# A change to a kernel

A Trainium2 kernel in raw Bass. Each change is traced through the code before it is run; then its result is given, and at the end why.

## The inputs

From the reference program:

~~~python
D_MODEL = 1024
BATCH = 1
SEQ = 512
DEPTH = 2
D_FF = 4 * D_MODEL
NORM_EPS = 1e-6
N_EVEN = (DEPTH + 1) // 2
N_ODD = DEPTH // 2
GDN_HEADS = 8
GDN_HEAD_DIM = 64
GDN_WIDTH = GDN_HEADS * GDN_HEAD_DIM
GDN_CONV = 4
GDN_CHUNK = 64
SC_WIDTH = D_MODEL - GDN_WIDTH
SC_CONV = 3
EVEN_IN = 4 * GDN_WIDTH + 2 * GDN_HEADS + 3 * SC_WIDTH
NSA_HEADS = 16
NSA_HEAD_DIM = D_MODEL // NSA_HEADS
NSA_KV_GROUPS = 4
NSA_HPG = NSA_HEADS // NSA_KV_GROUPS
NSA_KV_WIDTH = NSA_KV_GROUPS * NSA_HEAD_DIM
CMP_BLOCK = 32
CMP_STRIDE = 16
CMP_HIDDEN = 256
SEL_BLOCK = 64
N_SELECT = 16
WINDOW = 512
Q_BLOCK = 128
ODD_IN = NSA_HEADS * NSA_HEAD_DIM + 6 * NSA_KV_WIDTH + 3 * NSA_HEADS
ROPE_THETA = 500000.0
ROPE_DIM = NSA_HEAD_DIM // 4
N_HEADS = D_MODEL // 128
QK_NOPE_DIM = 64
QK_ROPE_DIM = 32
QK_HEAD_DIM = QK_NOPE_DIM + QK_ROPE_DIM
V_HEAD_DIM = 64
ATTN_WIDTH = N_HEADS * V_HEAD_DIM
Q_LORA_RANK = D_MODEL // 4
KV_LORA_RANK = D_MODEL // 4
ROPE_THETA_2 = 10000.0
N_BRANCHES = 2
def setup_inputs(seed=0):
    out = dict(first_inputs(seed))
    for name, value in second_inputs(seed + 1).items():
        if name != "x":
            out[name + "_2"] = value
    return out
def setup_inputs(seed=0):
    import zlib
    import numpy as np
    out = dict(_drawn_inputs(seed))
    spreads = {}
    factors = {'mix_norm': 4.146,
     'mlp_norm': 5.125,
     'final_norm': 5.281,
     'ev_o_norm': 8.0,
     'od_cmp_pos': 3.553,
     'norm_g_2': 4.035,
     'q_latent_g_2': 8.0,
     'kv_latent_g_2': 8.0,
     'w_uq_2': 3.502,
     'q_head_g_2': 8.0,
     'k_head_g_2': 8.0,
     'b_merge_2': 7.545}
    for name, (base, spread) in spreads.items():
        noise = np.random.default_rng([zlib.crc32(name.encode()), seed]).standard_normal(out[name].shape)
        drawn = base * np.exp(spread * noise) if base else spread * noise
        out[name] = jnp.asarray(drawn.astype(out[name].dtype))
    for name, factor in factors.items():
        out[name] = (out[name] * factor).astype(out[name].dtype)
    return out
~~~

## The kernel

This version passes the check below. Parts that the changes do not touch are left out, as marked.

~~~python
import numpy as np
from concourse import mybir
F32 = mybir.dt.float32
F32R = mybir.dt.float32r
BF16 = mybir.dt.bfloat16
ACT = mybir.ActivationFunctionType
ALU = mybir.AluOpType
AX = mybir.AxisListType.X
P = 128
T = 512
D = 1024
KT = D // P
NT = T // P
FF_PARTS = 4
RING = 3
TILES = 8
# ... lines 17 to 20 left out
N_CMP = T // 16
# ... lines 22 to 25 left out
FK = T // 2 // P
# ... lines 27 to 36 left out
NSA_STEPS = [(0, (0, 1)), (1, (0, 1)), (2, (0,)), (2, (1,)), (3, (0,)), (3, (1,))]
NSA_ITEMS = [(j, qt, brs) for j in range(8) for qt, brs in NSA_STEPS]
NSA_LAST = len(NSA_STEPS) - 1
def columns(widths):
    at, out = 0, {}
# ... lines 42 to 50 left out
PARAMS, PARAMS_N = columns([
# ... lines 52 to 57 left out
AB_ROWS = 40
def rope_rows(theta, rot, base, width):
    f4 = np.float32
    half = rot // 2
    inv = (f4(theta) ** (-np.arange(half, dtype=f4) / f4(half))).astype(f4)
    ang = np.arange(T, dtype=f4)[None, :] * inv[:, None]
    cos, sin, part = np.ones((P, T), f4), np.zeros((P, T), f4), np.zeros((P, P), f4)
# ... lines 65 to 73 left out
def constant_arrays():
# ... lines 75 to 84 left out
    cos, sin, _ = rope_rows(10000.0, MLA_ROPE, 0, MLA_ROPE)
    sin = np.where(np.arange(P)[:, None] % MLA_ROPE < MLA_ROPE // 2, -sin, sin)
    ang = 2 * np.pi * (np.arange(P)[:, None] * np.arange(P)[None, :] % P) / P
    norm = 1.0 / np.sqrt(T * P)
# ... lines 89 to 92 left out
def stream_of(inp):
# ... lines 94 to 96 left out
    def add(tiles):
        tiles = list(tiles)
        assert len(tiles) % TILES == 0
        for n in range(0, len(tiles), TILES):
            blocks.append(np.concatenate(tiles[n:n + TILES], 1))
    def out_major(w):
# ... lines 103 to 112 stand in the diff
    ab[:, 0:GDN_H], ab[:, 32:32 + GDN_H] = w[:, 2048:2056], w[:, 2056:2064]
    blocks.append(pad(np.concatenate([ab[k:k + P] for k in range(0, D, P)], 1), TILES * P))
    for first in (512, 0, 1024, 1536):
        add(out_major(w[:, first:first + 512]))
    for m in range(4):
        for first in (2064 + 512, 2064 + 1024, 2064):
# ... lines 119 to 133 left out
    for key, half in NSA_FRONT:
# ... lines 135 to 152 left out
        for part in (ckv, cq, kpe, uf):
# ... lines 154 to 162 left out
        add(b for k in range(FK) for part in (dft_even, dft_odd) for b in in_major(part[k * P:(k + 1) * P]))
        pa, pf = out_major(inp["w_attn_proj_2"][l]), out_major(inp["w_fourier_proj_2"][l])
# ... lines 165 to 172 left out
    def put(name, a, n=0):
        at = PARAMS[name][0] + n
        out[:a.shape[0], at:at + a.shape[1]] = a
# ... lines 176 to 197 left out
        gain = inp["q_head_g_2"][l]
# ... lines 199 to 201 left out
        gain = inp["k_head_g_2"][l]
# ... lines 203 to 208 left out
GDN_TILES = [("qkv", i) for i in QKV_ORDER] + [("z", i) for i in range(4)]\
# ... lines 210 to 224 left out
ROOTS_AT = {4: (4, 1), 6: (6, 3), 14: (0, 5), 17: (2, 7)}
# ... lines 226 to 234 left out
    if key[0] in ("kk1", "kk2", "qk"):
        return [(key[0], 2 * key[1] + s) for s in range(2)]
    if key[0] in ("y5", "d5"):
# ... lines 238 to 243 left out
        NSA_FRONT += [(("q", 3 + 4 * kv + 2 * m), 0)] if 2 * kv + m < 3 else []
NSA_FRONT = [((("ks", 0), half) if key == ("q", 8) else (key, half)) for key, half in NSA_FRONT]
# ... lines 246 to 251 stand in the diff
    def use(key, pool):
        b = pool * GEMM_BANKS + turn[pool] % 4
        turn[pool] += 1
        take(key, b, key in early or pool == 1 and key[0] not in ("lat", "hs2", "kpe"))
    def take(key, b, announced=True):
        bank[key] = (b, uses[b], fills[b])
        uses[b] += 1
        fills[b] += announced
    def take_pair(key, b):
        take(key, b)
        beside[key] = uses[b + 1]
    def gemm(keys, blocks, pool=0, apart=False):
        nonlocal at
        if apart:
            early.update(keys[:-1])
        for key in keys:
# ... lines 268 to 273 stand in the diff
        for key in keys:
            split[key] = len(split)
    def norm(n):
        scratch("ssq", n)
        if n != "final":
            splits(*[("h", n, k) for k in range(KT)])
    def each(name, *rest, n):
# ... lines 281 to 291 stand in the diff
        gemm([tile], 1)
        for k in range(KT):
# ... lines 294 to 321 left out
    for key, half in NSA_FRONT:
# ... lines 323 to 339 left out
        for key in keys:
# ... lines 341 to 349 left out
    for l in range(LAYERS2):
# ... lines 351 to 380 left out
        for m in range(KT):
            each("ga", l, m, n=1)
            each("gf", l, m, n=1)
# ... lines 384 to 390 stand in the diff
    at = (nc.sbuf_base + 63) // 64 * 64
    top = nc.sbuf_usable_end
    def put(name, shape, offset, dtype=F32):
        size = (4 * int(np.prod(shape[1:])) + 31) // 32 * 32
        assert offset + size <= top, (name, offset + size - top)
        return nc.alloc_sbuf_tensor_at(name, shape, dtype, offset=offset), offset + size
    c.x, at = put("x", [P, KT, T], at)
    c.raw, at = put("raw", [P, RING, TILES * P], at)
    c.w_hi, at = put("w_hi", [P, RING, TILES * P], at, F32R)
    c.w_lo, at = put("w_lo", [P, RING, TILES * P], at, F32R)
    c.stage, at = put("stage", [P, 3, T], at)
    c.common, at = put("common", [P, COMMON_N], at)
    c.params, at = put("params", [P, PARAMS_N], at)
    c.tiny, at = put("tiny", [P, 64], at)
    c.norm_r, _ = put("norm_r", [P, 2, T], at, F32R)
    c.norm, at = put("norm", [P, 2, T], at)
    at_rstd = at
    c.XT, _ = put("XT", [P, 2, T], at)
    c.rope_x, _ = put("rope_x", [P, 3, T], at)
    c.rstd, at = put("rstd", [P, 2, T], at)
    c.sq, at = put("sq", [P, 2, T], at)
    at = (at + 63) // 64 * 64
    phase = at
    at += 4 * max(PHASE_N, PHASE0_N + 2 * T)
    at = (at + 63) // 64 * 64
    c.phase0, _ = put("phase0", [P, PHASE0_N], phase)
    c.eg, _ = put("eg", [P, 2, T], phase + 4 * PHASE0_N)
    c.phase1, _ = put("phase1", [P, PHASE1_N], phase)
    c.phase2, _ = put("phase2", [P, PHASE2_N], phase)
    tail = (top - 2 * 32768) // 64 * 64
    h, a, local = tail, tail + 32768, at
    c.h_hi, _ = put("h_hi", [P, KT, T], h, F32R)
    c.h_lo, _ = put("h_lo", [P, KT, T], h + 16384, F32R)
    c.a_hi, _ = put("a_hi", [P, KT, T], a, F32R)
# ... lines 425 to 431 stand in the diff
    c.z, o = put("z", [P, 4, T], o)
    c.Ld, _ = put("Ld", [P, GDN_H * NT, BASE], o)
    c.MT, o = put("MT", [P, 2, T], o)
    c.Ls, _ = put("Ls", [P, BASE, BASE], o)
    c.kbe, o = put("kbe", [P, NT, P], o)
    c.vtok, o = put("vtok", [P, NT, P], o)
    c.outer, _ = put("outer", [P, BASE * BASE // 4], o)
    c.Y5, o = put("Y5", [P, 8 * 32], o)
    c.Y6, o = put("Y6", [P, 8 * 64], o)
    c.inv, _ = put("inv", [P, BASE, BASE], o)
    c.invT, _ = put("invT", [P, BASE, BASE], o + 4096)
# ... lines 443 to 446 left out
    c.gc_row, _ = put("gc_row", [P, T], o)
# ... lines 448 to 451 left out
    c.S, o = put("S", [P, 4, P], h)
# ... lines 453 to 456 left out
    c.AT0, _ = put("AT0", [P, 4, T], a)
    c.AT1, _ = put("AT1", [P, 4, T], a + 16384)
# ... lines 459 to 485 left out
    c.v2, _ = put("v2", [P, NT, T], local)
    c.z_a, _ = put("z_a", [P, 4, T], o)
    c.z_f, _ = put("z_f", [P, 4, T], o + 8192)
    c.cn_hi, o = put("cn_hi", [P, 4, T], o, F32R)
    c.cn_lo, o = put("cn_lo", [P, 4, T], o, F32R)
    c.d_hi, _ = put("d_hi", [P, FK, FG, 2 * P], o, F32R)
    c.d_lo, _ = put("d_lo", [P, FK, FG, 2 * P], o + 8192, F32R)
    c.m_hi, _ = put("m_hi", [P, KT, T], o, F32R)
    c.m_lo, _ = put("m_lo", [P, KT, T], o + 16384, F32R)
    c.q2_r, _ = put("q2_r", [P, MLA_H, T], o, F32R)
    c.q2, o = put("q2", [P, MLA_H, T], o)
    c.k2_r, _ = put("k2_r", [P, 4, T], o, F32R)
    c.k2, o = put("k2", [P, 4, T], o)
    c.k2_pe_r, _ = put("k2_pe_r", [P, 2, T], o, F32R)
    c.k2_pe, o = put("k2_pe", [P, 2, T], o)
    c.k_hi, _ = put("k_hi", [P, 4, T], a, F32R)
    c.q_hi, _ = put("q_hi", [P, 4, T], a + 16384, F32R)
    odd = [put("u_odd_0", [P, 2, T // 2], o)[0]]
    c.q_root, _ = put("q_root", [P, NT, MLA_H], o + 2048)
    o += 4096
    c.head_t, _ = put("head_t", [P, 2, T], a + 16384)
# ... lines 507 to 514 left out
    c.sig, _ = put("sig", [P, 4, T], local)
    c.probT2, _ = put("probT2", [P, 2, 2, T], a + 8192)
    c.kpe, _ = put("kpe", [P, T], a + 8192 + 4096)
    c.k_root, _ = put("k_root", [P, 4, T], a)
    c.kn = [far[:, 0, :], far[:, 1, :], c.probT2[:, 0, 0, :], c.probT2[:, 0, 1, :]]
    assert o <= tail, o - tail
    c.u_f, _ = put("u_f", [P, 4, T], a + 16384 + 8192)
def add_semaphores(nc, ctx, c):
    def sem(name):
        return ctx.enter_context(nc.semaphore(name))
    c.raw_loaded = [sem(f"raw_loaded_{i}") for i in range(RING)]
    c.bank_filled = [sem(f"bank_filled_{i}") for i in range(8)]
    c.bank_read = [sem(f"bank_read_{i}") for i in range(8)]
# ... lines 528 to 533 left out
    c.phase2_loaded = sem("phase2_loaded")
    c.out_written = sem("out_written")
# ... lines 536 to 546 stand in the diff
    c.norm_sum = sem("norm_sum")
    c.norm_ready = sem("norm_ready")
# ... lines 549 to 607 left out
def program_tensor(pe, nc, c, block, bank, split, beside, early):
    mm = nc.tensor.matmul
    ident, ones = c.common[:, 0:P], c.common[:, P:2 * P]
    sums = [0]
    def claim(key):
        b, n, _ = bank[key]
# ... lines 614 to 617 left out
        b, n, _ = bank[key]
# ... lines 619 to 625 left out
    def read(key):
        b, n, _ = bank[key]
        pe.wait_ge(c.bank_read[b], n + 1)
    def three(out, w_hi, w_lo, x_hi, x_lo, first, last):
        mm(out, w_hi, x_lo, start=first, stop=False)
        mm(out, w_lo, x_hi, start=False, stop=False)
        return mm(out, w_hi, x_hi, start=False, stop=last)
    def gemm(key, x_hi, x_lo, tile0=0, needs=None, cols=T, view=None, beside=None, width=P):
        out = claim(key)[0:width, 0:cols]
        if view:
            out = view(out)
        for k in range(len(x_hi)):
            b, t = block[key][0] + (tile0 + k) // TILES, (tile0 + k) % TILES
            if k == 0 or t == 0:
                pe.wait_ge(c.w_lo_ready, b + 1)
            if needs:
                needs(k)
            w = slice(t * width, t * width + width)
            ins = three(out, c.w_hi[:, b % RING, w], c.w_lo[:, b % RING, w], x_hi[k], x_lo[k],
                        k == 0, k == len(x_hi) - 1)
            if t == TILES - 1:
                ins.then_inc(c.block_used, 1)
            elif key in early and k == len(x_hi) - 1:
                ins.then_inc(fill(key), 1)
            if beside:
                beside(k)
    def token_major(keys, x_hi, x_lo, n_in, needs=None, beside=None):
        outs = [claim(key) for key in keys]
        first, last = block[keys[0]]
        for k in range(n_in):
            b, half = first + k // 2, k % 2
# ... lines 657 to 669 left out
    def sum_squares(key, over, n=1, rows=P):
        out = claim(key)
        for k in range(n):
            i = sums[0]
            pe.wait_ge(c.sq_ready, i + 1)
            mm(out[0:rows, :], over, c.sq[0:rows, i % 2, :], start=k == 0, stop=k == n - 1).then_inc(c.sq_used, 1)
            sums[0] += 1
    def norm_sum(n):
# ... lines 678 to 680 left out
        mm(out[:, :], ones, c.norm[:, i % 2, :], start=True, stop=True).then_inc(fill(("ssq", n)), 1)
    def tiles(t, n=KT, first=0):
        return [t[:, first + k, :] for k in range(n)]
    def parted(*key, first=0):
# ... lines 685 to 697 stand in the diff
    k0 = {n: c.phase0[:, a:a + w] for n, (a, w) in PHASE0.items()}
    chunks = [slice(ch * P, ch * P + P) for ch in range(NT)]
    pair = [slice(64 * s, 64 * s + 64) for s in range(2)]
    low, high = pair
# ... lines 702 to 817 left out
        gemm(tile, h_hi, h_lo, beside=beside_tile(t))
# ... lines 819 to 882 left out
        both = out[:, 0:2 * n].rearrange("p (b g c) -> p b g c", b=2, g=5)
# ... lines 884 to 896 left out
    for key, half in NSA_FRONT:
# ... lines 898 to 904 left out
        ins = mm(out[:, tt:tt + 1], c.norm[0:1, NORMS.index(2) % 2, tt * P:tt * P + P], ones[0:1, 0:1], start=True, stop=True)
# ... lines 906 to 909 left out
        ins = nc.tensor.transpose(out[:, 48 * tt:48 * tt + 48], c.gate_row[0:48, tt * P:tt * P + P], ident[0:48, 0:48])
    ins.then_inc(fill(("gateT",)), 1)
    pa = {n: c.params[:, a:a + w] for n, (a, w) in PARAMS.items()}
# ... lines 913 to 916 left out
        ins = mm(out[:, 0:P], pa["cmp_k_w2"][:, k * P:k * P + P], c.hid_k[:, k, :], start=k == 0, stop=k == 1)
# ... lines 918 to 1010 left out
    for l in range(LAYERS2):
# ... lines 1012 to 1122 left out
        for k in range(FK):
            for g in range(FG):
# ... lines 1125 to 1128 left out
                if k == 0:
                    ins = mm(out[0:1, P:2 * P], c.u_f[:, g, T // 2:T // 2 + 1], k2["dft_d"][:, 0:P], start=False, stop=True,
                             skip_group_check=True)
                ins.then_inc(fill(key), 1)
        outs = [claim(("f", l, g)) for g in range(FG)]
        first = block[("f", l, 0)][0]
        for k in range(FK):
            pe.wait_ge(c.w_lo_ready, first + k + 1)
            slot, last = (first + k) % RING, k == FK - 1
# ... lines 1138 to 1154 left out
def x_final(eng, c, bank, n, k):
    if n == 0:
        eng.wait_ge(c.x_loaded[k // 2], 16)
        return
    if n == 4:
        eng.wait_ge(c.final_ready, k + 1)
        return
    key = {1: ("out", 0, k), 2: ("down", 0, FF_PARTS - 1, k), 3: ("out", 1, k), "final": ("down", 1, FF_PARTS - 1, k),
           5: ("out2", 0, k)}[n]
    b, use, _ = bank[key]
    eng.wait_ge(c.bank_read[b], use + 1)
def norm_gain(c, pa, n, k):
    if n == "final":
        return c.tiny[:, 24 + k:25 + k]
    name, first = {0: ("mix_norm", 0), 1: ("mlp_norm", 0), 2: ("mix_norm", KT), 3: ("mlp_norm", KT), 5: ("norm2", KT)}[n]
    return pa[name][:, first + k:first + k + 1]
def by_phase(row):
    return row.rearrange("p (h c) -> p h c", h=8)
def block_positions(pa):
# ... lines 1174 to 1180 stand in the diff
    eps = pa["eps"]
    count = {"w": 0, "sq": 0, "used": 0, "rstd": 0, "step": 0, "norm_sq": 0}
    reader = [None, None]
    def weights(upto):
        while count["w"] <= min(upto, n_blocks - 1):
            b = count["w"]
            act.wait_ge(c.raw_loaded[b % RING], 16 * (b // RING + 1))
# ... lines 1188 to 1193 stand in the diff
        weights(block[key][1] + 2)
        if key in early:
            return filled(key)
        act.wait_ge(c.block_used, block[key][1] + 1)
        return c.psum[bank[key][0]]
    def filled(key):
        b, _, n = bank[key]
        act.wait_ge(c.bank_filled[b], n + 1)
        return c.psum[b]
    def read(key):
        b, n, _ = bank[key]
        act.wait_ge(c.bank_read[b], n + 1)
    def release(key):
        return c.bank_read[bank[key][0]]
    def step(ins):
        ins.then_inc(c.scalar_step, 1)
        count["step"] += 1
        act.wait_ge(c.scalar_step, count["step"])
# ... lines 1212 to 1216 left out
    def square(src, rows=P):
# ... lines 1218 to 1220 left out
    def log_mean(dst, key, width, n=1, rows=P):
# ... lines 1222 to 1226 left out
        for key, out in zip(keys, outs):
            log_mean(out, key, width, n)
        for key, out in zip(keys, outs):
# ... lines 1230 to 1232 left out
    def hi(key, dst, after=None):
        if after:
            read(after)
        elif key in source:
            act.wait_ge(c.split_src, source[key] + 1)
        f(dst, c.stage[:, split[key] % 3, :], ACT.Copy).then_inc(c.split_hi, 1)
    def norm_square(n, k):
        slot = NORMS.index(n) % 2
        if k == 0:
            dst = c.norm[:, slot, :]
        else:
            i = count["norm_sq"]
            dst = square_buffer(i, c.norm_sum, i + 1)
            count["norm_sq"] += 1
        f(dst, c.x[:, k, :], ACT.Square).then_inc(c.norm_sq, 1)
    def norm_hi(n, k):
        f(c.h_hi[:, k, :], c.x[:, k, :], ACT.Copy, scale=norm_gain(c, pa, n, k)).then_inc(c.split_hi, 1)
# ... lines 1250 to 1254 left out
    def norm_root(n):
        out = c.norm[:, NORMS.index(n) % 2, :]
        f(out, filled(("ssq", n))[:, :], ACT.Ln, bias=eps, scale=1.0 / D).then_inc(release(("ssq", n)), 1)
        read(("ssq", n))
        f(out, out, ACT.Exp, scale=-0.5).then_inc(c.norm_ready, 1)
    def products_before_norm(n, *key):
        for m in range(KT):
            passed(*key, m)
# ... lines 1263 to 1281 stand in the diff
            else:
                products_before_norm((2, "final")[layer], "down", layer, q)
# ... lines 1284 to 1365 left out
        last = GDN_TILES[t - 1] if t else ("",)
# ... lines 1367 to 1419 left out
    def step_hi(ch):
        key, cols = ("ya", ch), slice(ch * P, ch * P + P)
        read(("o", ch))
        f(c.a_hi[:, 0:4, cols], c.stage[:, split[key] % 3, :].rearrange("p (a i) -> p a i", a=4), ACT.Copy).then_inc(c.split_hi, 1)
    def step_root(ch):
        log_mean(c.on_r[:, :], ("on", ch), GDN_D)
        read(("on", ch))
        f(c.on_r[:, :], c.on_r[:, :], ACT.Exp, scale=-0.5).then_inc(c.on_root, 1)
# ... lines 1428 to 1434 left out
    for m in range(NT, KT):
        passed("outb", m)
        if m == NT + 1:
# ... lines 1438 to 1444 stand in the diff
    read(("gl_gates",))
    f(c.gate_row[0:48, :], c.gate_row[0:48, :], ACT.Sigmoid).then_inc(c.gate_ready, 1)
    act.wait_ge(c.kc_pad, 2)
    for kv in range(2):
        f(by_phase(c.kc_hi[:, kv, 4, :])[:, :, 0:2], block_positions(pa), ACT.Copy).then_inc(c.kc_hi_ready, 1)
# ... lines 1450 to 1461 left out
    def gather(i):
        key, rows = rope_tiles[i]
# ... lines 1464 to 1470 left out
    for kv in range(2):
        for m in range(2):
# ... lines 1473 to 1475 left out
            dst, src = c.hid_k[:, m, :], out[:, 0:P]
            if kv:
                dst = c.hid_v[:, m, :].rearrange("p (g n c) -> p g n c", g=4, n=4)
                src = src.rearrange("p (g c) -> p g c", g=4).unsqueeze(2).to_broadcast([P, 4, 4, N_CMP])
# ... lines 1480 to 1483 left out
    key = ("kcb",)
    act.wait_ge(c.kcb_clear, 1)
    for s in range(2):
        rows = slice(64 * s, 64 * s + 64)
        src = filled(key)[rows, 0:P].rearrange("p (n s c) -> p n s c", s=2, c=N_CMP)[:, :, s]
        ins = f(c.kcb[rows, :, s, :], src, ACT.Copy)
# ... lines 1490 to 1496 left out
        key = ("pcT", qt)
        f(c.pcT[:, :, qt * P:(qt + 1) * P], filled(key)[:, :].rearrange("p (i q) -> p i q", i=4), ACT.Copy)\
            .then_inc(release(key), 1)
    first = block[("v", 0)][0]
# ... lines 1501 to 1527 left out
    for i in range(len(NSA_ITEMS) + 3):
        if 2 <= i < len(NSA_ITEMS) + 2:
            key, (_, qt, brs) = ("t1", i - 2), NSA_ITEMS[i - 2]
            n, end = i - 2, len(brs) * (qt + 1) * P
# ... lines 1532 to 1544 left out
        if i >= 4 and (i - 4) % len(NSA_STEPS) == NSA_LAST:
            j = (i - 4) // len(NSA_STEPS)
            act.wait_ge(c.attn_out, j + 1)
            f(c.a_hi[:, j, :], c.psum[bank[("o1", j)][0]][:, :], ACT.Copy).then_inc(c.attn_hi, 1)
# ... lines 1549 to 1555 stand in the diff
        first = block[("ckv", l, 0)][1]
        weights(first + 2)
# ... lines 1558 to 1622 left out
        key, q_root = ("hs2", l, "q"), c.q_root[:, :, :].rearrange("p n h -> p (n h)")
# ... lines 1624 to 1627 left out
        f(q_root, q_root, ACT.Exp, scale=-0.5).then_inc(c.q_root_ready, 1)
# ... lines 1629 to 1675 left out
        for m in range(KT):
            for branch, name in enumerate(("ga", "gf")):
# ... lines 1678 to 1680 left out
                f(gate, gate, ACT.Sigmoid, bias=pa["merge"][:, at:at + 1]).then_inc(c.sig_ready, 1)
# ... lines 1682 to 1685 left out
        if l < LAYERS2 - 1:
            products_before_norm(5 + l, "out2", l)
# ... lines 1688 to 1694 stand in the diff
    pa = {n: c.params[:, a:a + w] for n, (a, w) in PARAMS.items()}
    ident = c.common[:, 0:P]
    count = {"step": 0, "rstd": 0, "norm_sq": 0, "norm_sum": 0}
    def product(key):
        if key in early:
            return filled(key)
        dve.wait_ge(c.block_used, block[key][1] + 1)
        return c.psum[bank[key][0]]
    def filled(key):
        b, _, n = bank[key]
        dve.wait_ge(c.bank_filled[b], n + 1)
        return c.psum[b]
    def read(key):
        b, n, _ = bank[key]
        dve.wait_ge(c.bank_read[b], n + 1)
    def release(key):
        return c.bank_read[bank[key][0]]
    def step(ins):
        ins.then_inc(c.vector_step, 1)
        count["step"] += 1
        dve.wait_ge(c.vector_step, count["step"])
# ... lines 1716 to 1719 left out
    def stage(key, writes=True):
# ... lines 1721 to 1723 left out
    def lo(key, hi, dst):
        dve.wait_ge(c.split_hi, split[key] + 1)
        tt_op(dst, stage(key, False), hi.bitcast(F32), ALU.subtract).then_inc(c.split_lo, 1)
# ... lines 1727 to 1731 left out
    def norm_add(n, k):
        count["norm_sq"] += 1
        if k > 1:
            add_square(NORMS.index(n) % 2)
    def add_square(slot):
# ... lines 1737 to 1740 left out
        tt_op(c.norm[:, slot, :], c.norm[:, slot, :], c.sq[:, i % 2, :], ALU.add).then_inc(c.norm_sum, 1)
# ... lines 1742 to 1746 left out
    def sums_before_norm(n, *key):
        for m in range(KT):
            add_to_x((*key, m), m)
            if m:
                norm_lo(n, m - 1)
                norm_add(n, m)
        norm_lo(n, KT - 1)
        norm_add(n, KT)
# ... lines 1755 to 1772 stand in the diff
    v.memset(c.X[:, :, :], 0.0).then_inc(c.x_clear, 1)
    dve.wait_ge(c.params_loaded, 16)
# ... lines 1775 to 1782 left out
    tt_op(x_row, product(key)[ab, :], r[ab, :], ALU.mult).then_inc(release(key), 1)
# ... lines 1784 to 1950 left out
    def step_lo(ch):
        key, cols = ("ya", ch), slice(ch * P, ch * P + P)
# ... lines 1953 to 1983 left out
    add_to_x(("outb", NT + 1), NT + 1)
# ... lines 1985 to 1991 stand in the diff
    v.memset(c.kcb[:, :, :, :], 0.0).then_inc(c.kcb_clear, 1)
    r = root(2)
    key = ("gl_gates",)
    tt_op(c.gate_row[0:48, :], product(key)[0:48, :], r[0:48, :], ALU.mult).then_inc(release(key), 1)
    dve.wait_ge(c.kc_pad, 2)
    for n in range(5):
        if n < 4:
            kv, i = n // 2, n % 2
            bank_key = (("kc", "vc")[kv], i)
            tt_op(stage(("kc", kv, i)), product(bank_key)[:, :], r, ALU.mult).then_inc(release(bank_key), 1)
        if n:
# ... lines 2003 to 2009 left out
            for g in range(2):
                for s in range(2):
                    rows = slice(64 * s, 64 * s + 64)
                    hi_part, lo_part = [by_phase(t[rows, kv, 2 * i + g, :])[:, :, 0:N_CMP].rearrange("p h c -> p c h")
# ... lines 2014 to 2017 left out
    for key, half in NSA_FRONT:
        if key[0] == "q":
            stt(c.q[:, key[1], :], product(key)[:, :], NSA_D ** -0.5, r, ALU.mult, ALU.mult).then_inc(release(key), 1)
        if half:
            i, n = 2 * key[1] + key[2], 5 * N_CMP
            out, low = product(key), c.rope_t[:, i, 0:n]
# ... lines 2024 to 2086 left out
    for i in range(len(NSA_ITEMS) + 2):
        if i < len(NSA_ITEMS):
            key, (_, qt, brs) = ("s1", i), NSA_ITEMS[i]
            n, end = len(brs), (qt + 1) * P
# ... lines 2091 to 2094 left out
        if 1 <= i <= len(NSA_ITEMS):
# ... lines 2096 to 2098 left out
            w, end = 2 * len(brs), (qt + 1) * P
# ... lines 2100 to 2104 left out
                    v.tensor_scalar(e, e, c.nb[:, n % 4, m:m + 1], c.gate[:, qt, g:g + 1], ALU.mult, ALU.mult)\
                        .then_inc(c.prob_ready, 1)
# ... lines 2107 to 2113 stand in the diff
    r = root("final")
    for k in range(KT):
        stt(c.x[:, k, :], c.x[:, k, :], pa["final_norm"][:, k:k + 1], r, ALU.mult, ALU.mult).then_inc(c.final_ready, 1)
# ... lines 2117 to 2119 left out
    for l in range(LAYERS2):
# ... lines 2121 to 2123 left out
        for i in LATENTS:
            key = (("cq", "ckv")[i // 2], l, i % 2)
            tt_op(c.c[:, i, :], product(key)[:, :], r, ALU.mult).then_inc(release(key), 1)
# ... lines 2127 to 2132 left out
        t0, t1 = c.head_t[pe_rows, 0, :], c.head_t[pe_rows, 1, :]
# ... lines 2134 to 2256 left out
        for m in range(KT + 1):
            if m < KT:
# ... lines 2259 to 2268 left out
                tt_op(stage(("m", l, m)), g[0], g[1], ALU.add).then_inc(c.split_src, 1)
# ... lines 2270 to 2276 left out
def rope_keys_hi(c, l):
    return [c.k_pe_hi[:, :], c.norm_r[:, 1 - NORMS.index(4 + l) % 2, :]]
def squares_before(l):
# ... lines 2280 to 2286 stand in the diff
        c = Core()
        c.in_common, c.in_phase0, c.in_phase1, c.in_phase2, c.in_params = in_common, in_phase0, in_phase1, in_phase2, in_params
# ... lines 2289 to 2292 left out
        c.row_dram = nc.dram_tensor("row_dram", [2 * GDN_H, T], F32)[:, :]
# ... lines 2294 to 2297 left out
        def _(sp):
            for i in range(KT // 2):
                if i == 1:
                    sp.dma_start(c.raw[:, 0, 0:TILES * AB_ROWS], in_weights[0][:, 0:TILES * AB_ROWS]).then_inc(c.raw_loaded[0], 16)
                sp.dma_start(c.x[:, 2 * i:2 * i + 2, :], in_x[2 * i * P:2 * (i + 1) * P, :].rearrange("(k p) t -> p k t", p=P))\
                    .then_inc(c.x_loaded[i], 16)
            for b in range(1, RING):
                sp.dma_start(c.raw[:, b, :], in_weights[b]).then_inc(c.raw_loaded[b], 16)
# ... lines 2306 to 2316 stand in the diff
                bnk, use, _ = bank[("out2", LAYERS2 - 1, m)]
                sp.wait_ge(c.bank_read[bnk], use + 1)
                sp.dma_start(out[m * P:m * P + P, :], c.x[:, m, :]).then_inc(c.out_written, 16)
            sp.wait_ge(c.out_written, 16 * KT)
        @blocks.gpsimd
        def _(pool):
# ... lines 2323 to 2344 stand in the diff
def kernel(**inputs):
# ... lines 2346 to 2359 left out
~~~

## The check

Each version is built for the chip and then run in the instruction-level simulator with its race detector on. The run must end, and the outputs must be finite and agree with the reference within bounds. A version can fail by a data race, a semaphore race, a deadlock, NaN or inf, wrong values, a read of memory that it has not written, or a refusal by the build. The simulator fills memory that was never written with NaN and refuses most reads of bytes that still belong to an earlier tile.

## Change 1, to the kernel above

~~~diff
--- before.py
+++ after.py
@@ -103,10 +103,16 @@
         return [w[k:k + P, m:m + P] for m in range(0, w.shape[1], P) for k in range(0, w.shape[0], P)]
     def in_major(w):
         return [w[k:k + P, m:m + P] for k in range(0, w.shape[0], P) for m in range(0, w.shape[1], P)]
+    def by_pairs(w):
+        for g in range(w.shape[1] // (2 * P)):
+            for first in range(0, w.shape[0] // P, 4):
+                for out, into in ((1, 0), (0, 0), (0, 1), (1, 1)):
+                    for k in (first, first + 2):
+                        yield w[(k + into) * P:(k + into + 1) * P, (2 * g + out) * P:(2 * g + out + 1) * P]
     def mlp(layer):
         up, down = inp["w_up"][layer], inp["w_down"][layer]
         for q in range(FF_PARTS):
-            add(out_major(up[:, q * D:(q + 1) * D]))
+            add(by_pairs(up[:, q * D:(q + 1) * D]))
             add(out_major(down[q * D:(q + 1) * D]))
     w = inp["ev_w_in"][0]
     ab = np.zeros((D, AB_ROWS), w.dtype)
@@ -246,6 +252,13 @@
 BESIDE_V = [[("pcT", n) for n in range(NT) if k == (0, 1, 3, 5)[n]] + [("rope", 2)] * (k == 1) for k in range(KT)]
 ROPE_QUERIES = {0: (0,), 1: (1,)}
 NORMS = [0, 1, 2, 3, "final", 4, 5]
+HALF = T // 2
+PAIRS = KT // 2
+W_S1, W_11, W_12, W_22, W_S2, W_S3, W_S4 = range(7)
+X_11, X_21, X_22, X_T1, X_T2, X_T3, X_T4 = range(7)
+SEVEN = [("p1", W_11, X_11), ("p2", W_12, X_21), ("p6", W_S2, X_T2), ("p3", W_S4, X_22), ("p7", W_S3, X_T3),
+         ("p5", W_S1, X_T1), ("p4", W_22, X_T4)]
+SUM_BLOCK = 2 * P
 def plan_core():
     block, bank, split, beside, early = {}, {}, {}, {}, set()
     uses, fills, turn, at = [0] * 8, [0] * 8, [0, 0], 0
@@ -268,6 +281,10 @@
             block[key] = (at, at + blocks - 1)
             use(key, pool)
         at += blocks
+    def at_block(n):
+        nonlocal at
+        at += n
+        return at - n
     def scratch(*key):
         use(key, 1)
     def splits(*keys):
@@ -281,11 +298,21 @@
         for m in range(n):
             gemm([(name, *rest, m)], 1)
     def mlp(layer):
-        norm(2 * layer + 1)
+        scratch("ssq", 2 * layer + 1)
+        splits(*[(part, 2 * layer + 1, i) for i in range(PAIRS) for part in ("hx", "ht")])
         for q in range(FF_PARTS):
-            each("up", layer, q, n=KT)
+            for g in range(PAIRS):
+                block[("up", layer, q, g)] = (at_block(2), 0)
+                for n, (name, _, _) in enumerate(SEVEN):
+                    b = 4 * (g % 2) + n // 2
+                    if n % 2 == 0:
+                        beside[("up", layer, q, g, b)] = uses[b]
+                    take(("up", layer, q, g, name), b, n % 2 == 1)
             splits(*[("a", layer, q, m) for m in range(KT)])
-            each("down", layer, q, n=KT)
+            for m in range(KT):
+                key = ("down", layer, q, m)
+                block[key] = (at_block(1),) * 2
+                take(key, m % 4, False)
     norm(0)
     gemm([("ab",)], 1)
     for t, tile in enumerate(GDN_TILES):
@@ -384,7 +411,8 @@
             gemm([("ya2", l, m), ("yf2", l, m)], 1, apart=True)
             splits(("m", l, m))
         each("out2", l, n=KT)
-    return block, bank, split, beside, early, at
+    sums = [block[key][0] + n for key in block if key[0] == "up" for n in range(2)]
+    return block, bank, split, beside, early, at, sums
 class Core:
     pass
 def place(nc, c):
@@ -425,7 +453,17 @@
     c.a_lo, _ = put("a_lo", [P, KT, T], a + 16384, F32R)
     room = tail - local
     assert room > 0
-    c.relu, _ = put("relu", [P, 2, T], local)
+    c.raw_s, o = put("raw_s", [P, RING, 3 * SUM_BLOCK], local)
+    c.w_hi_s, o = put("w_hi_s", [P, RING, 3 * SUM_BLOCK], o, F32R)
+    c.w_lo_s, o = put("w_lo_s", [P, RING, 3 * SUM_BLOCK], o, F32R)
+    c.relu, o = put("relu", [P, 2, T], o)
+    c.part, o = put("part", [P, 3, HALF], o)
+    c.first, o = put("first", [P, 2, HALF], o)
+    c.t_sum, o = put("t_sum", [P, 4, HALF], o)
+    hs = a - 2 * 4 * PAIRS * 7 * HALF
+    assert o <= hs, o - hs
+    c.hs_hi, o = put("hs_hi", [P, PAIRS, 7, HALF], hs, F32R)
+    c.hs_lo, _ = put("hs_lo", [P, PAIRS, 7, HALF], o, F32R)
     c.qkv, o = put("qkv", [P, 12, T], local)
     c.wT, _ = put("wT", [P, 4, T], local + 4 * 2048)
     c.u, _ = put("u", [P, 4, T], local + 8 * 2048)
@@ -536,11 +574,14 @@
     c.w_hi_ready = sem("w_hi_ready")
     c.w_lo_ready = sem("w_lo_ready")
     c.block_used = sem("block_used")
+    c.weight_sums = sem("weight_sums")
+    c.t_ready = sem("t_ready")
     c.split_src = sem("split_src")
     c.split_hi = sem("split_hi")
     c.split_lo = sem("split_lo")
     c.vector_step = sem("vector_step")
     c.scalar_step = sem("scalar_step")
+    c.relu_ready = sem("relu_ready")
     c.sq_ready = sem("sq_ready")
     c.sq_used = sem("sq_used")
     c.norm_sq = sem("norm_sq")
@@ -685,13 +726,38 @@
         return lambda k: pe.wait_ge(c.split_lo, split[(*key, first + k)] + 1)
     h_hi, h_lo = tiles(c.h_hi), tiles(c.h_lo)
     a_hi, a_lo = tiles(c.a_hi), tiles(c.a_lo)
+    def weight_block(i):
+        hi, lo = (c.w_hi, c.w_lo) if i < 4 else (c.w_hi_s, c.w_lo_s)
+        return hi, lo, (i if i < 4 else i - 4) * SUM_BLOCK
+    def seven(layer, q, g, half, first):
+        b = block[("up", layer, q, g)][0] + half
+        pe.wait_ge(c.w_lo_ready, b + 1)
+        for n, (name, w, x) in enumerate(SEVEN):
+            key = ("up", layer, q, g, name)
+            bnk, hi, lo, at = bank[key][0], *weight_block(w)
+            if half == 0 and n % 2 == 0:
+                pe.wait_ge(c.bank_read[bnk], beside[("up", layer, q, g, bnk)])
+            out = c.psum[bnk][:, n % 2 * HALF:n % 2 * HALF + HALF]
+            for k in range(2):
+                i, cols = 2 * half + k, slice(at + k * P, at + k * P + P)
+                if first:
+                    pe.wait_ge(c.split_lo, split[("ht" if x >= X_T1 else "hx", 2 * layer + 1, i)] + 1)
+                w_hi, w_lo, x_hi, x_lo = hi[:, b % RING, cols], lo[:, b % RING, cols], c.hs_hi[:, i, x, :], c.hs_lo[:, i, x, :]
+                mm(out, w_hi, x_lo, start=half == k == n % 2 == 0, stop=False, skip_group_check=True)
+                mm(out, w_lo, x_hi, start=False, stop=False, skip_group_check=True)
+                ins = mm(out, w_hi, x_hi, start=False, stop=half == k == 1, skip_group_check=True)
+            if n == len(SEVEN) - 1:
+                ins.then_inc(c.block_used, 1)
+            elif half and n % 2:
+                ins.then_inc(c.bank_filled[bnk], 1)
     def mlp(layer):
         n = 2 * layer + 1
         for q in range(FF_PARTS):
-            for m in range(KT):
-                gemm(("up", layer, q, m), h_hi, h_lo, needs=parted("h", n) if q == m == 0 else None)
-                if q == m == 0:
+            for g in range(PAIRS):
+                seven(layer, q, g, 0, q == g == 0)
+                if q == g == 0:
                     norm_sum(n)
+                seven(layer, q, g, 1, q == g == 0)
             for m in range(KT):
                 gemm(("down", layer, q, m), a_hi, a_lo, needs=parted("a", layer, q) if m == 0 else None)
     gemm(("ab",), h_hi, h_lo, needs=parted("h", 0), width=AB_ROWS)
@@ -1174,7 +1240,7 @@
     return pa["cmp_pos"].rearrange("p (c h) -> p h c", c=2)
 def source_numbers(split):
     return {key: n for n, key in enumerate(k for k in split if k[0] in ("cn", "m"))}
-def program_scalar(act, nc, c, block, bank, split, early, n_blocks):
+def program_scalar(act, nc, c, block, bank, split, early, n_blocks, sums):
     f = nc.scalar.activation
     source = source_numbers(split)
     pa = {n: c.params[:, a:a + w] for n, (a, w) in PARAMS.items()}
@@ -1188,6 +1254,9 @@
             if b >= RING:
                 act.wait_ge(c.block_used, b - RING + 1)
             n = TILES * (P if b else AB_ROWS)
+            if b in sums:
+                act.wait_ge(c.weight_sums, sums.index(b) + 1)
+                f(c.w_hi_s[:, b % RING, :], c.raw_s[:, b % RING, :], ACT.Copy)
             f(c.w_hi[:, b % RING, 0:n], c.raw[:, b % RING, 0:n], ACT.Copy).then_inc(c.w_hi_ready, 1)
             count["w"] += 1
     def product(key):
@@ -1263,19 +1332,48 @@
             if m:
                 norm_tile(n, m - 1)
         norm_tile(n, KT - 1)
+    def pair_hi(n, k):
+        x_final(act, c, bank, n, k)
+        i, gain = k // 2, norm_gain(c, pa, n, k)
+        if k % 2:
+            f(c.hs_hi[:, i, X_21:X_22 + 1, :].rearrange("p b t -> p (b t)"), c.x[:, k, :], ACT.Copy, scale=gain).then_inc(c.split_hi, 1)
+        else:
+            f(c.hs_hi[:, i, X_11, :], c.x[:, k, 0:HALF], ACT.Copy, scale=gain)
+        norm_square(n, k)
+    def sums_hi(n, i):
+        act.wait_ge(c.t_ready, (n // 2) * PAIRS + i + 1)
+        f(c.hs_hi[:, i, X_T1:X_T4 + 1, :].rearrange("p b t -> p (b t)"), c.t_sum[:, :, :].rearrange("p b t -> p (b t)"), ACT.Copy)\
+            .then_inc(c.split_hi, 1)
+    def products_before_pairs(n, *key):
+        for m in range(KT):
+            passed(*key, m)
+            if m:
+                pair_hi(n, m - 1)
+                if m % 2 == 0:
+                    sums_hi(n, m // 2 - 1)
+        pair_hi(n, KT - 1)
+        sums_hi(n, PAIRS - 1)
     def passed(*key):
         weights(block[key][1] + 2)
     def mlp(layer):
-        weights(block[("up", layer, 0, 0)][1] + 2)
+        weights(block[("up", layer, 0, 0)][0] + 2)
         norm_root(2 * layer + 1)
+        def squared(q, g):
+            for m in (2 * g, 2 * g + 1):
+                key = ("a", layer, q, m)
+                act.wait_ge(c.relu_ready, (layer * FF_PARTS + q) * KT + m + 1)
+                act.wait_ge(c.split_lo, split[key] - 2)
+                step(f(c.stage[:, split[key] % 3, :], c.relu[:, m % 2, :], ACT.Square))
+                hi(key, c.a_hi[:, m, :])
         for q in range(FF_PARTS):
-            for m in range(KT):
-                up, key, i = ("up", layer, q, m), ("a", layer, q, m), (layer * FF_PARTS + q) * KT + m
-                passed(*up)
-                read(up)
-                act.wait_ge(c.split_lo, split[key] - 2)
-                step(f(c.stage[:, split[key] % 3, :], c.relu[:, i % 2, :], ACT.Square))
-                hi(key, c.a_hi[:, m, :])
+            for g in range(PAIRS):
+                key = ("up", layer, q, g, "p1")
+                weights(block[key[:4]][0] + 2)
+                if g:
+                    squared(q, g - 1)
+                weights(block[key[:4]][0] + 3)
+                f(c.first[:, g % 2, :], filled((*key[:4], "p2"))[:, 0:HALF], ACT.Copy).then_inc(release(key), 1)
+            squared(q, PAIRS - 1)
             if q < FF_PARTS - 1:
                 for m in range(KT):
                     passed("down", layer, q, m)
@@ -1438,7 +1536,7 @@
             step_root(NT - 1)
     step_hi(NT - 1)
     act.dma_start(c.phase1[:, :], c.in_phase1).then_inc(c.phase1_loaded, 16)
-    products_before_norm(1, "out", 0)
+    products_before_pairs(1, "out", 0)
     mlp(0)
     weights(block[("gl_gates",)][1] + 2)
     norm_root(2)
@@ -1549,7 +1647,7 @@
     act.wait_ge(c.attn_out, 8)
     f(c.a_hi[:, 7, :], c.psum[bank[("o1", 7)][0]][:, :], ACT.Copy).then_inc(c.attn_hi, 1)
     act.dma_start(c.phase2[:, :], c.in_phase2).then_inc(c.phase2_loaded, 16)
-    products_before_norm(3, "out", 1)
+    products_before_pairs(3, "out", 1)
     act.wait_ge(c.gain_ready, 1)
     mlp(1)
     for l in range(LAYERS2):
@@ -1688,7 +1786,7 @@
         else:
             for m in range(KT):
                 passed("out2", l, m)
-def program_vector(dve, nc, c, block, bank, split, early):
+def program_vector(dve, nc, c, block, bank, split, early, sums):
     v = nc.vector
     tt_op, stt = v.tensor_tensor, v.scalar_tensor_tensor
     source = source_numbers(split)
@@ -1755,18 +1853,124 @@
     def add_to_x(key, m):
         out = product(key)
         tt_op(c.x[:, m, :], c.x[:, m, :], out[:, :], ALU.add).then_inc(release(key), 1)
+    def marked(ins):
+        ins.then_inc(c.vector_step, 1)
+        count["step"] += 1
+        return count["step"]
+    def after(n):
+        dve.wait_ge(c.vector_step, n)
+    def weight_sums(b):
+        slot = b % RING
+        part = [c.raw[:, slot, n * SUM_BLOCK:(n + 1) * SUM_BLOCK] for n in range(4)]
+        part += [c.raw_s[:, slot, n * SUM_BLOCK:(n + 1) * SUM_BLOCK] for n in range(3)]
+        dve.wait_ge(c.raw_loaded[slot], 16 * (b // RING + 1))
+        tt_op(part[W_S3], part[W_11], part[W_S1], ALU.subtract)
+        s1 = marked(tt_op(part[W_S1], part[W_S1], part[W_22], ALU.add))
+        yield
+        after(s1)
+        s2 = marked(tt_op(part[W_S2], part[W_S1], part[W_11], ALU.subtract))
+        yield
+        after(s2)
+        tt_op(part[W_S4], part[W_12], part[W_S2], ALU.subtract).then_inc(c.weight_sums, 1)
+        yield
+    def all_sums(b):
+        for _ in weight_sums(b):
+            pass
+    def input_sums(n, i):
+        g1, g2 = [norm_gain(c, pa, n, 2 * i + s) for s in range(2)]
+        x1, x2, t = c.x[:, 2 * i, :], c.x[:, 2 * i + 1, :], c.t_sum
+        x_final(dve, c, bank, n, 2 * i)
+        x_final(dve, c, bank, n, 2 * i + 1)
+        if n == 3 or i:
+            dve.wait_ge(c.split_lo, split[("ht", n, i - 1)] + 1 if i else split[("ht", 1, PAIRS - 1)] + 1)
+        v.tensor_scalar(c.part[:, 0, :], x1[:, 0:HALF], g1, None, ALU.mult)
+        gained = marked(v.tensor_scalar(c.part[:, 1, :], x1[:, HALF:T], g1, None, ALU.mult))
+        after(gained)
+        t1 = marked(tt_op(t[:, 0, :], c.part[:, 1, :], c.part[:, 0, :], ALU.subtract))
+        stt(t[:, 2, :], x2[:, HALF:T], g2, c.part[:, 1, :], ALU.mult, ALU.subtract)
+        after(t1)
+        t2 = marked(stt(t[:, 1, :], x2[:, HALF:T], g2, t[:, 0, :], ALU.mult, ALU.subtract))
+        after(t2)
+        stt(t[:, 3, :], x2[:, 0:HALF], g2, t[:, 1, :], ALU.mult, ALU.subtract).then_inc(c.t_ready, 1)
+    def pair_lo(n, i):
+        dve.wait_ge(c.split_hi, split[("hx", n, i)] + 1)
+        for k, src, rows in ((2 * i, c.x[:, 2 * i, 0:HALF], slice(X_11, X_11 + 1)), (2 * i + 1, c.x[:, 2 * i + 1, :], slice(X_21, X_22 + 1))):
+            hi_part, lo_part = [t[:, i, rows, :].rearrange("p b t -> p (b t)") for t in (c.hs_hi, c.hs_lo)]
+            ins = stt(lo_part, src, norm_gain(c, pa, n, k), hi_part.bitcast(F32), ALU.mult, ALU.subtract)
+        ins.then_inc(c.split_lo, 1)
+    def sums_lo(n, i):
+        dve.wait_ge(c.split_hi, split[("ht", n, i)] + 1)
+        tt_op(c.hs_lo[:, i, X_T1:X_T4 + 1, :], c.t_sum[:, :, :], c.hs_hi[:, i, X_T1:X_T4 + 1, :].bitcast(F32), ALU.subtract)\
+            .then_inc(c.split_lo, 1)
+    def sums_before_pairs(n, *key):
+        first = block[("up", n // 2, 0, 0)][0]
+        last = block[(*key, KT - 1)][1]
+        for m in range(KT):
+            add_to_x((*key, m), m)
+            if m:
+                norm_add(n, m)
+            if m % 2:
+                input_sums(n, m // 2)
+            if m % 2 == 0 and m:
+                pair_lo(n, m // 2 - 1)
+                sums_lo(n, m // 2 - 1)
+            b = block[(*key, m)][1] + RING
+            if b >= first and (m == KT - 1 or block[(*key, m + 1)][1] + RING > b):
+                all_sums(b)
+        norm_add(n, KT)
+        pair_lo(n, PAIRS - 1)
+        sums_lo(n, PAIRS - 1)
     def mlp(layer, next_norm):
         r = root(2 * layer + 1)
+        def low(q, m):
+            lo(("a", layer, q, m), c.a_hi[:, m, :], c.a_lo[:, m, :])
+        def rectified(m):
+            y = c.relu[:, m % 2, :]
+            stt(y, y, 0.0, r, ALU.max, ALU.mult).then_inc(c.relu_ready, 1)
         for q in range(FF_PARTS):
-            for m in range(KT + 1):
-                if m < KT:
-                    i, key = (layer * FF_PARTS + q) * KT + m, ("up", layer, q, m)
-                    stt(c.relu[:, i % 2, :], product(key)[:, :], 0.0, r, ALU.max, ALU.mult).then_inc(release(key), 1)
-                if m:
-                    lo(("a", layer, q, m - 1), c.a_hi[:, m - 1, :], c.a_lo[:, m - 1, :])
+            for g in range(PAIRS):
+                first = block[("up", layer, q, g)][0]
+                end = block[("up", layer, q, PAIRS - 1)][0] + 2
+                ahead = [weight_sums(b) if b < end else iter(()) for b in (first + RING, first + RING + 1)]
+                key = {name: ("up", layer, q, g, name) for name, _, _ in SEVEN}
+                y1, y2, p1 = c.relu[:, 0, :], c.relu[:, 1, :], c.first[:, g % 2, :]
+                def out(name, with_name):
+                    n = [name for name, _, _ in SEVEN].index(name)
+                    return filled(key[with_name])[:, n % 2 * HALF:n % 2 * HALF + HALF]
+                if g:
+                    low(q, 2 * g - 2)
+                next(ahead[0], None)
+                if g:
+                    low(q, 2 * g - 1)
+                next(ahead[0], None)
+                next(ahead[0], None)
+                read(key["p1"])
+                tt_op(y1[:, 0:HALF], out("p2", "p2"), p1, ALU.add).then_inc(release(key["p2"]), 1)
+                tt_op(c.part[:, 0, :], out("p6", "p3"), p1, ALU.add).then_inc(release(key["p6"]), 1)
+                read(key["p6"])
+                tt_op(c.part[:, 1, :], out("p7", "p5"), c.part[:, 0, :], ALU.add).then_inc(release(key["p7"]), 1)
+                u4 = marked(tt_op(c.part[:, 2, :], out("p5", "p5"), c.part[:, 0, :], ALU.add))
+                read(key["p7"])
+                tt_op(y2[:, HALF:T], out("p5", "p5"), c.part[:, 1, :], ALU.add).then_inc(release(key["p5"]), 1)
+                after(u4)
+                tt_op(y1[:, HALF:T], out("p3", "p3"), c.part[:, 2, :], ALU.add).then_inc(release(key["p3"]), 1)
+                next(ahead[1], None)
+                read(key["p3"])
+                rectified(0)
+                dve.wait_ge(c.block_used, first + 2)
+                tt_op(y2[:, 0:HALF], c.psum[bank[key["p4"]][0]][:, 0:HALF], c.part[:, 1, :], ALU.add).then_inc(release(key["p4"]), 1)
+                next(ahead[1], None)
+                read(key["p4"])
+                rectified(1)
+                next(ahead[1], None)
+            low(q, KT - 2)
+            low(q, KT - 1)
             if q < FF_PARTS - 1:
                 for m in range(KT):
                     add_to_x(("down", layer, q, m), m)
+                    b = block[("down", layer, q, m)][1] + RING
+                    if b in sums:
+                        all_sums(b)
             else:
                 sums_before_norm(next_norm, "down", layer, q)
     v.memset(c.XT[:, :, :], 0.0).then_inc(c.x_clear, 1)
@@ -1985,7 +2189,7 @@
     step_lo(NT - 1)
     for m in range(NT + 2, KT):
         add_to_x(("outb", m), m)
-    sums_before_norm(1, "out", 0)
+    sums_before_pairs(1, "out", 0)
     mlp(0, 2)
     v.memset(c.kc_hi[:, :, :, :].bitcast(F32), 0.0).then_inc(c.kc_pad, 1)
     v.memset(c.kc_lo[:, :, :, :].bitcast(F32), 0.0).then_inc(c.kc_pad, 1)
@@ -2107,7 +2311,7 @@
         if i >= 5 and (i - 5) % len(NSA_STEPS) == NSA_LAST:
             out_parts((i - 5) // len(NSA_STEPS))
     out_parts(7)
-    sums_before_norm(3, "out", 1)
+    sums_before_pairs(3, "out", 1)
     tt_op(c.tiny[:, 24:24 + KT], pa["final_norm"], pa["norm2"][:, 0:KT], ALU.mult).then_inc(c.gain_ready, 1)
     dve.wait_ge(c.gain_ready, 1)
     mlp(1, "final")
@@ -2280,7 +2484,7 @@
     return 8 + 4 + l * (4 + 1 + 4 + 6)
 def build(nc, in_x, in_weights, in_common, in_phase0, in_phase1, in_phase2, in_params, out):
     from contextlib import ExitStack
-    block, bank, split, beside, early, n_blocks = plan_core()
+    block, bank, split, beside, early, n_blocks, sums = plan_core()
     assert in_weights.shape[0] == n_blocks, (in_weights.shape, n_blocks)
     ctx = ExitStack()
     with ctx:
@@ -2306,11 +2510,7 @@
             sp.dma_start(c.common[:, :], c.in_common).then_inc(c.common_loaded, 16)
             sp.dma_start(c.params[:, PARAMS_FIRST:], c.in_params[:, PARAMS_FIRST:]).then_inc(c.params_rest, 16)
             sp.dma_start(c.phase0[:, :], c.in_phase0).then_inc(c.phase0_loaded, 16)
-            with sp.Fori(1, n_blocks // RING) as turn:
-                for slot in range(RING):
-                    sp.wait_ge(c.w_lo_ready, (turn - 1) * RING + slot + 1)
-                    sp.dma_start(c.raw[:, slot, :], in_weights[turn * RING + slot]).then_inc(c.raw_loaded[slot], 16)
-            for b in range(n_blocks // RING * RING, n_blocks):
+            for b in range(RING, n_blocks):
                 sp.wait_ge(c.w_lo_ready, b - RING + 1)
                 sp.dma_start(c.raw[:, b % RING, :], in_weights[b]).then_inc(c.raw_loaded[b % RING], 16)
             for m in range(KT):
@@ -2323,22 +2523,19 @@
             def low_part(slot, n=TILES * P):
                 return nc.gpsimd.tensor_tensor(c.w_lo[:, slot, 0:n], c.raw[:, slot, 0:n], c.w_hi[:, slot, 0:n].bitcast(F32),
                                                ALU.subtract)
-            for b in range(RING):
+            def low_sums(slot):
+                nc.gpsimd.tensor_tensor(c.w_lo_s[:, slot, :], c.raw_s[:, slot, :], c.w_hi_s[:, slot, :].bitcast(F32), ALU.subtract)
+            for b in range(n_blocks):
                 pool.wait_ge(c.w_hi_ready, b + 1)
-                low_part(b, TILES * (P if b else AB_ROWS)).then_inc(c.w_lo_ready, 1)
-            with pool.Fori(1, n_blocks // RING) as turn:
-                for slot in range(RING):
-                    pool.wait_ge(c.w_hi_ready, turn * RING + slot + 1)
-                    low_part(slot).then_inc(c.w_lo_ready, 1)
-            for b in range(n_blocks // RING * RING, n_blocks):
-                pool.wait_ge(c.w_hi_ready, b + 1)
-                low_part(b % RING).then_inc(c.w_lo_ready, 1)
+                if b in sums:
+                    low_sums(b % RING)
+                low_part(b % RING, TILES * (P if b else AB_ROWS)).then_inc(c.w_lo_ready, 1)
         @blocks.scalar
         def _(act):
-            program_scalar(act, nc, c, block, bank, split, early, n_blocks)
+            program_scalar(act, nc, c, block, bank, split, early, n_blocks, sums)
         @blocks.vector
         def _(dve):
-            program_vector(dve, nc, c, block, bank, split, early)
+            program_vector(dve, nc, c, block, bank, split, early, sums)
         @blocks.tensor
         def _(pe):
             program_tensor(pe, nc, c, block, bank, split, beside, early)
~~~

### Trace

1. Hunks in order.
- `by_pairs` reorders the `up` weight stream.
- New constants index seven weight blocks and seven input blocks.
- `plan_core` gives each pair of output tiles two blocks, four banks and seven keys. It splits `hx`/`ht`, puts `down` on bank m%4, and returns `sums`.
- `place` adds `raw_s`, `w_hi_s`, `w_lo_s`, `part`, `first`, `t_sum`, `hs_hi`, `hs_lo`.
- Semaphores `weight_sums`, `t_ready`, `relu_ready` are new.
- TensorE gains `seven`. ScalarE gains `pair_hi`, `sums_hi`, `squared` and a sums copy in `weights`. VectorE gains sum generators and the recombination. SP and Pool loops are unrolled.

2. Algebra. `by_pairs` yields (out,into) = (1,0),(0,0),(0,1),(1,1), so raw parts 0..3 are A21, A11, A12, A22. `weight_sums` gives S3=A11-A21, then S1=A21+A22 in place, S2=S1-A11, S4=A12-S2. Inputs: T1=B12-B11, T3=B22-B12, T2=B22-T1, and slot 3 is B21-T2. That last one has reversed sign, and y2's first half is `p4 + part 1`, which matches. C12 = p3+(p5+p6+p1), C22 = p5+(p7+p6+p1), C11 = p2+p1. Values agree. Half h, k=0,1 uses input pair 2h+k, as `first` in (0,4) and k in (first, first+2) store it; tile width 128 at `at + k*P` matches.

3. PSUM bits. Is the odd product's missing start harmful? `start=half == k == n % 2 == 0` is true only for n even, half 0, k 0. The Trainium skill's PSUM page says first_mm clears the whole bank, and a later write with clear bits overwrites. Columns 256..511 therefore overwrite first and accumulate afterwards, including across half 1. Bank 3 or 7 holds p4 alone and has its own start.

4. Bank counts. Pair g takes bank 4*(g%2)+n//2, with 2,2,2,1 uses. Releases: ScalarE p1; VectorE p2, p6, p7, p5, p3, p4. The sums are 2,2,2,1. `beside` stores the uses before the even key, and TensorE waits for it in half 0. Can VectorE release p2 before ScalarE releases p1? `read(key["p1"])` stands first. Engine conflicts: p1 is read after `filled(p2)`, p6 after p3's fill, p7 after p5's fill, and p4 after `block_used >= first + 2`, the count that half 1's n=6 produces. All reads follow the last write to that bank, while pair g+1 writes the other four. The `ssq` key is planned before the ups, so g=1 waits for `norm_root` to release its bank.

5. Same-engine dependencies. The skill's VectorE page says DRAIN does not make read-after-write safe. `part 0` is guarded by `read(p6)`, `part 1` by `read(p7)`, `part 2` by `after(u4)`, y1 by `read(p3)`, y2 by `read(p4)`. In `input_sums`, `gained`, `t1` and `t2` are each waited on. In the generators S2 waits s1 and S4 waits s2; S3 is issued before s1.

6. Weight ring. DMA of b waits `w_lo_ready >= b-2`, so Pool and ScalarE have finished raw[slot] and raw_s[slot]. VectorE then waits `raw_loaded[slot]`, S4 increments `weight_sums`, ScalarE copies, Pool subtracts. `w_hi_s` is rewritten only after `block_used >= b-2`. The order of `sums` is ascending. With U the first block of a quarter, pairs 0..2 generate U+3,4; U+5,6; U+7 (U+8 is excluded by `end`). The next U, U+1, U+2 come at down m=5,6,7. No block is missed or done twice.

7. Deadlock at pair g. ScalarE: weights(first+2), squared(g-1), weights(first+3), p1 copy. Copying first+3 needs `block_used >= first+1` (half 0 of g) and the sums of first+3. VectorE makes those before waiting for p1, after `low` of pair g-1, which ScalarE feeds earlier. Sum first+4 is finished after `rectified(1)`, and ScalarE needs it only at g+1. For g=0, q=0: U+2 is summed at m=7 of `sums_before_pairs`. Down, m=6: ScalarE needs U', which VectorE sums at m=5. No cycle.

8. Entry to the MLP. With one block per `out` tile, ScalarE m=6 needs sum(first), made at VectorE m=5; m=7 needs first+1, made at m=6 after `pair_lo(2)`/`sums_lo(2)`, the last of whose high parts ScalarE wrote at m=6. VectorE norm_add(7) needs square 6, made after passed(7); that is satisfied. With two tiles per block, sums come at m=3,5,7 and are needed from m=4; satisfied too. Split order hx0,ht0,hx1... matches both engines. The count stays eight, so the stage rotation is kept.

9. Overwrites. `first[g%2]` is rewritten after p2's fill at g+2, and TensorE had waited there for pair g's p2 and p6 reads. `relu` is rewritten after `low(q, 2g-1)`, which follows both squares. Stage use is held by `split[key] - 2`. `t_sum` waits for `ht` of i-1; `t_ready` reaches 4 at n=1 and 8 at n=3. a_hi is written after relu_ready, so TensorE is past the previous down.

10. Aliasing. hs starts 57344 bytes below `a`, covering the whole h area and 24576 bytes below tail. `pair_hi(0)` waits for VectorE's read of the first `out` product, so earlier TensorE reads there are complete; `out` itself reads the a area, as far as printed. At the end `norm_hi(2, 0)` waits for a down product of q=3, after every `seven`.

11. Space. New buffers take 3*9216+4096+3072+2048+4096 = 40960 bytes, and hs needs 24576 more, so tail-local must reach 65536. The parameter and phase widths are left out, so the total cannot be formed. `assert o <= hs` would refuse a shortage. The older layouts also fill much of this area, but the printed lines do not prove the room.

12. Legality. New VectorE operands are SBUF fp32 or one PSUM input; Pool touches SBUF only; each matmul writes 256 columns in one bank. Pointer gains are [P,1].

13. Weighing: no ordering or arithmetic fault was found. The remaining risks are the unprovable space total and slight extra rounding. The riskiest new access is p2's half of a bank shared with ScalarE's p1 read, closed by `read(key["p1"])`. The forecast is that the version will pass.

Verdict before the run: it passes the check (chance of passing: 80 in 100).

### Result

The version passed the check. It also gave the right result on a Trainium2 chip.

## Why change 1 passed

A near version failed with a data race:

~~~text
PsumBankConflict: PSUM bank conflict (core 0): Activation READ(banks0) and the earlier PE WRITE(banks0) both use PSUM bank 0, partitions 0-31, and nothing orders them: the earlier instruction is PE instruction #1450 and engine Activation is only synchronized with PE instructions through #1444.
Prior Instruction I-10283 :  PE Matmult out=[dt.float32@banks0_set+256:[[1024, 128], [1, 256]]] in=[dt.float32r@hs_hi_78_set+5632:[[7168, 128], [1, 256]], dt.float32r@w_hi_51_set+2688:[[3072, 128], [1, 128]]] start_tensor_calc=False stop_tensor_calc=True tile_size=(128, 128) tile_position=(0, 0)  update:S[bank_filled_0]++1
[cut]
~~~

From that version to this one:

~~~diff
--- before.py
+++ after.py
@@ -257,5 +257,5 @@
 W_S1, W_11, W_12, W_22, W_S2, W_S3, W_S4 = range(7)
 X_11, X_21, X_22, X_T1, X_T2, X_T3, X_T4 = range(7)
-SEVEN = [("p1", W_11, X_11), ("p2", W_12, X_21), ("p3", W_S4, X_22), ("p6", W_S2, X_T2), ("p7", W_S3, X_T3),
+SEVEN = [("p1", W_11, X_11), ("p2", W_12, X_21), ("p6", W_S2, X_T2), ("p3", W_S4, X_22), ("p7", W_S3, X_T3),
          ("p5", W_S1, X_T1), ("p4", W_22, X_T4)]
 SUM_BLOCK = 2 * P
@@ -308,5 +308,5 @@
                     if n % 2 == 0:
                         beside[("up", layer, q, g, b)] = uses[b]
-                    take(("up", layer, q, g, name), b, n < len(SEVEN) - 1)
+                    take(("up", layer, q, g, name), b, n % 2 == 1)
             splits(*[("a", layer, q, m) for m in range(KT)])
             for m in range(KT):
@@ -749,5 +749,5 @@
             if n == len(SEVEN) - 1:
                 ins.then_inc(c.block_used, 1)
-            elif half:
+            elif half and n % 2:
                 ins.then_inc(c.bank_filled[bnk], 1)
     def mlp(layer):
@@ -1373,5 +1373,5 @@
                     squared(q, g - 1)
                 weights(block[key[:4]][0] + 3)
-                f(c.first[:, g % 2, :], filled(key)[:, 0:HALF], ACT.Copy).then_inc(release(key), 1)
+                f(c.first[:, g % 2, :], filled((*key[:4], "p2"))[:, 0:HALF], ACT.Copy).then_inc(release(key), 1)
             squared(q, PAIRS - 1)
             if q < FF_PARTS - 1:
@@ -1935,7 +1935,7 @@
                 key = {name: ("up", layer, q, g, name) for name, _, _ in SEVEN}
                 y1, y2, p1 = c.relu[:, 0, :], c.relu[:, 1, :], c.first[:, g % 2, :]
-                def out(name):
+                def out(name, with_name):
                     n = [name for name, _, _ in SEVEN].index(name)
-                    return filled(key[name])[:, n % 2 * HALF:n % 2 * HALF + HALF]
+                    return filled(key[with_name])[:, n % 2 * HALF:n % 2 * HALF + HALF]
                 if g:
                     low(q, 2 * g - 2)
@@ -1946,22 +1946,20 @@
                 next(ahead[0], None)
                 read(key["p1"])
-                tt_op(y1[:, 0:HALF], out("p2"), p1, ALU.add).then_inc(release(key["p2"]), 1)
-                u2 = marked(tt_op(c.part[:, 0, :], out("p6"), p1, ALU.add))
-                after(u2)
-                u3 = marked(tt_op(c.part[:, 1, :], out("p7"), c.part[:, 0, :], ALU.add))
-                dve.wait_ge(c.bank_filled[bank[key["p5"]][0]], bank[key["p5"]][2] + 1)
-                u4 = marked(tt_op(c.part[:, 2, :], out("p5"), c.part[:, 0, :], ALU.add))
-                after(u3)
-                tt_op(y2[:, HALF:T], out("p5"), c.part[:, 1, :], ALU.add).then_inc(release(key["p5"]), 1)
+                tt_op(y1[:, 0:HALF], out("p2", "p2"), p1, ALU.add).then_inc(release(key["p2"]), 1)
+                tt_op(c.part[:, 0, :], out("p6", "p3"), p1, ALU.add).then_inc(release(key["p6"]), 1)
+                read(key["p6"])
+                tt_op(c.part[:, 1, :], out("p7", "p5"), c.part[:, 0, :], ALU.add).then_inc(release(key["p7"]), 1)
+                u4 = marked(tt_op(c.part[:, 2, :], out("p5", "p5"), c.part[:, 0, :], ALU.add))
+                read(key["p7"])
+                tt_op(y2[:, HALF:T], out("p5", "p5"), c.part[:, 1, :], ALU.add).then_inc(release(key["p5"]), 1)
                 after(u4)
-                y1_full = marked(tt_op(y1[:, HALF:T], out("p3"), c.part[:, 2, :], ALU.add))
+                tt_op(y1[:, HALF:T], out("p3", "p3"), c.part[:, 2, :], ALU.add).then_inc(release(key["p3"]), 1)
                 next(ahead[1], None)
-                after(y1_full)
+                read(key["p3"])
                 rectified(0)
                 dve.wait_ge(c.block_used, first + 2)
-                n, b = 6, bank[key["p4"]][0]
-                y2_full = marked(tt_op(y2[:, 0:HALF], c.psum[b][:, 0:HALF], c.part[:, 1, :], ALU.add))
+                tt_op(y2[:, 0:HALF], c.psum[bank[key["p4"]][0]][:, 0:HALF], c.part[:, 1, :], ALU.add).then_inc(release(key["p4"]), 1)
                 next(ahead[1], None)
-                after(y2_full)
+                read(key["p4"])
                 rectified(1)
                 next(ahead[1], None)
~~~

Two products share most banks: `SEVEN` puts p1 in columns 0 to 255 of bank 0 or 4 and p2 in columns 256 to 511. The easiest break is ScalarE copying p1 out while TensorE still writes p2 beside it.

`f(c.first[:, g % 2, :], filled((*key[:4], "p2"))[:, 0:HALF], ACT.Copy)` holds the copy until p2's last matmul. `elif half and n % 2` gives the fill only to the second product of a bank.

The near version read `filled(key)`, p1's own fill. Its message names a PE write at `banks0_set+256` with `update:S[bank_filled_0]++1`. Offset 5632 is 3·1792+256, pair 3 of X_21; 2688 is 2048+512+128, W_12 with k=1. That is p2's last matmul. PE #1450 is six past #1444, the six matmuls of one product half.

VectorE's p6 and p7 reads now likewise wait for p3's and p5's fills. Swapping p6 before p3 makes `read(key["p6"])` count the first release of that bank, which p6's own add gives.

The rule is in the message and on the PSUM page: two engines on one bank and quadrant collide even at disjoint columns. TensorE's next `up` writes wait through `beside`; VectorE's p2 read waits at `read(key["p1"])`.

The trace in hindsight. The forecast was right. Step 4 decided it: "p1 is read after `filled(p2)`", with the p6 and p7 reads treated alike. Step 13 closes ScalarE against VectorE with `read(key["p1"])`; the pair that failed nearby was ScalarE against TensorE, which `filled` of p2 closes.

Step 11 is false in "New buffers take 3*9216+4096+3072+2048+4096 = 40960 bytes": 4096 of that is `relu`, which existed, so the new ones there take 36864. Its needed room of 65536 stands. Step 12 is false in "New VectorE operands are SBUF fp32": `hs_lo`, which VectorE writes, is F32R.

Steps 10 and 11 rested partly on left-out lines. The result settles the space doubt, since `assert o <= hs` held, and the rounding doubt for the tested inputs.

To carry over. When a change packs two matmul outputs into one PSUM bank and quadrant, check that each other engine's read of either half waits for the last matmul written there, or that the later matmuls wait for that read, and that release counts follow the order in which the keys were taken.
